# A change to a kernel

A Trainium2 kernel in raw Bass. Each change is traced through the code before it is run; then its result is given, and at the end why.

## The inputs

From the reference program:

~~~python
D_MODEL = 1024
BATCH = 1
SEQ = 256
DEPTH = 2
N_MIXERS = 2
N_META = 16
GDN_HEADS = 8
GDN_HEAD_DIM = 128
GDN_WIDTH = GDN_HEADS * GDN_HEAD_DIM
GDN_CONV = 4
CHUNK = 64
META_PAD = (-N_META) % CHUNK
SC_WIDTH = D_MODEL
SC_CONV = 3
D_FF = 2816
FFN_CONV = 3
N_LAYERS_A = (DEPTH + 1) // 2
N_LAYERS_B = DEPTH // 2
ALPHA = (2.0 * DEPTH) ** 0.25
BETA_INIT = (8.0 * DEPTH) ** -0.25
LN_EPS = 1e-5
RMS_EPS = 1e-6
L2_EPS = 1e-6
Q_BLOCK = 128
P_DIM = 256
MLA_HEADS = 8
MLA_NOPE = 64
MLA_ROPE = 32
MLA_V = 64
Q_LORA = 256
KV_LORA = 256
ROPE_BASE = 10000.0
SB_HEADS = 8
SB_DIM = 64
FOX_HEADS = 16
FOX_DIM = 64
D_FF_2 = ((-(-8 * D_MODEL // 3)) + 255) // 256 * 256
DEEPNORM_ALPHA = (2.0 * DEPTH) ** 0.25
DEEPNORM_BETA = (8.0 * DEPTH) ** -0.25
N_EVEN = (DEPTH + 1) // 2
N_ODD = DEPTH // 2
IN_A = Q_LORA + KV_LORA + MLA_ROPE
IN_B = 3 * SB_HEADS * SB_DIM
IN_C = 3 * FOX_HEADS * FOX_DIM + FOX_HEADS
MIX_A = MLA_HEADS * MLA_V + SB_HEADS * SB_DIM
def setup_inputs(seed=0):
    out = dict(first_inputs(seed))
    for name, value in second_inputs(seed + 1).items():
        if name != "x":
            out[name + "_2"] = value
    return out
def setup_inputs(seed=0):
    import zlib
    import numpy as np
    out = dict(_drawn_inputs(seed))
    spreads = {}
    factors = {'a_norm': 8.0, 'a_q_norm_2': 8.0, 'a_kv_norm_2': 8.0, 'ple_b_gate_2': 8.0}
    for name, (base, spread) in spreads.items():
        noise = np.random.default_rng([zlib.crc32(name.encode()), seed]).standard_normal(out[name].shape)
        drawn = base * np.exp(spread * noise) if base else spread * noise
        out[name] = __import__('jax').numpy.asarray(drawn.astype(out[name].dtype))
    for name, factor in factors.items():
        out[name] = (out[name] * factor).astype(out[name].dtype)
    return out
~~~

## The kernel

This version passes the check below. Parts that the changes do not touch are left out, as marked.

~~~python
from contextlib import ExitStack
import numpy as np
import concourse.bass as bass
from concourse import mybir
F32 = mybir.dt.float32
F32R = mybir.dt.float32r
ALU = mybir.AluOpType
ACT = mybir.ActivationFunctionType
AX = mybir.AxisListType.X
P = 128
D = 1024
KT = D // P
SEQ, META = 256, 16
L = SEQ + META
FF = 2816
FT = FF // P
# ... lines 17 to 21 left out
RING = 4
N_MIX, N_FFN0, N_B, N_FFN1 = SEQ + 6, SEQ + 4, SEQ + 2, SEQ
# ... lines 24 to 28 left out
U = {}
NU = 0
for _n, _c in _SIZES:
    U[_n] = NU
# ... lines 33 to 38 left out
for _n, _c in _PARAMS:
# ... lines 40 to 54 left out
DOWN_ORDER = [4, 5, 6, 7, 0, 1, 2, 3]
ROWS = ["a_out", "down0", "b_out", "down1", "m_out", "down2", "f_out", "down3"]
ROW_UNITS = [dict(_SIZES)[_n] for _n in ROWS]
ROW_BASE = {}
_at = 0
for _n, _c in zip(ROWS, ROW_UNITS):
    for _j in range(_c):
        ROW_BASE[U[_n] + _j] = _at + _j
    _at += _c
NEXT = ["up0", "b_in", "up1", "m_in", "up2", "gate0", "up3", "gate1"]
# ... lines 65 to 68 left out
X_SETS = ["h0", "gdn", "ln0", "ln1", "b", "ln2", "ln3", "x3", "att", "ln4", "ln5", "ple", "fox", "ln6", "ln7"]
X_HI_BEFORE, X_LO_BEFORE = {}, {}
# ... lines 71 to 77 stand in the diff
    names = ["gates", "decay1", "decay2", "decay3", "decay4", "mean", "ss_k", "rk"]
# ... lines 79 to 98 left out
def build(nc, w, h0, par, ca, cb, cs, pin, out):
    with ExitStack() as ctx:
        sems = {}
        def S(name):
            if name not in sems:
                sems[name] = ctx.enter_context(nc.semaphore(name))
            return sems[name]
        def sb(name, shape, dt=F32, where=ctx):
            return where.enter_context(nc.sbuf_tensor(name, shape, dt))
        raw = sb("raw", [P, RING, D])
        w_hi = sb("w_hi", [P, RING, D], F32R)
        w_lo = sb("w_lo", [P, RING, D], F32R)
        h = sb("h", [P, KT, L])
        r = sb("r", [P, KT, L])
        sq = sb("sq", [P, KT, L])
        x_hi = sb("x_hi", [P, KT, L], F32R)
        x_lo = sb("x_lo", [P, KT, L], F32R)
# ... lines 116 to 127 left out
        bank = [ctx.enter_context(nc.psum_tensor(f"bank{i}", [P, 512], F32)) for i in range(8)]
        acc, misc = bank[:4], bank[4:]
# ... lines 130 to 173 left out
        cv = sb("cv", [P, 2, N_MIX])
# ... lines 175 to 184 stand in the diff
        mask_r = sb("mask_r", [P, 2, P], F32R)
        stat = sb("stat", [P, 2, 3, 2])
        with ExitStack() as ffn:
            a_hi = sb("a_hi", [P, FT, N_FFN0], F32R, where=ffn)
# ... lines 189 to 194 stand in the diff
            c_hi = sb("c_hi", [P, 4, SEQ], F32R, where=att)
# ... lines 196 to 204 left out
        with ExitStack() as fox:
# ... lines 206 to 213 stand in the diff
            return (prob, probT)[j // 2][:, j % 2, 0:SEQ]
        def CBv(name, rows=slice(0, P)):
            return con_b[rows, CB[name]:CB[name] + dict(_CONST_B)[name]]
        block = ctx.enter_context(nc.Block())
# ... lines 218 to 223 stand in the diff
            return t.rearrange("p a (b two n) -> p a b two n", two=2, n=1 << lv)[:, :, :, side, :]
# ... lines 225 to 237 left out
        def one_head(base, hd, sign=0):
# ... lines 239 to 243 left out
        def _(sp):
            sp.dma_start(raw[:, 0, :], w[0]).then_inc(S("raw0"), 16)
            for half in range(2):
                sp.dma_start(h[:, 4 * half:4 * half + 4, :], h0[:, 4 * half:4 * half + 4, :]).then_inc(S(f"h0_in{half}"), 16)
# ... lines 248 to 262 left out
        def units(eng, u0, n, body):
            pre = RING if u0 < RING < n else 0
            full = (n - pre) // RING
            full = full if full > 1 else 0
# ... lines 267 to 272 left out
            for b in range(pre + full * RING, n):
# ... lines 274 to 277 left out
        def _(pe):
# ... lines 279 to 282 left out
            def three(o, wh, wl, xh, xl, first, last):
# ... lines 284 to 290 stand in the diff
                    for k in range(KT):
# ... lines 292 to 299 stand in the diff
                units(pe, u0 + (x_set is not None), n - (x_set is not None), body)
            def first_pair(u0, N, x_set, order, released):
                hi, lo = X_HI_BEFORE[x_set], X_LO_BEFORE[x_set]
                for i, k in enumerate(order):
                    c = slice(k * P, k * P + P)
                    for q, u in enumerate((u0, u0 + 1)):
                        if i == 0:
                            pe.wait_ge(S("lo_ready"), u + 1)
                            pe.wait_ge(S("acc_used"), released + q if released < u0 else u0)
                            pe.wait_ge(S("x_hi"), hi + 1)
                        elif q == 0:
                            pe.wait_ge(S("x_hi"), hi + i + 1)
                        o = acc[u % RING][:, 0:N]
                        mm = pe.matmul(o, w_hi[:, u % RING, c], x_hi[:, k, 0:N], start=(i == 0), stop=False)
                        if i == q == 0 and owed[0]:
                            mm.then_inc(S("unit_done"), 1)
                            owed[0] = 0
                        pe.matmul(o, w_lo[:, u % RING, c], x_hi[:, k, 0:N], start=False, stop=False)
                for i, k in enumerate(order):
                    pe.wait_ge(S("x_ready"), lo + i + 1)
                    c = slice(k * P, k * P + P)
                    for u in (u0, u0 + 1):
                        mm = pe.matmul(acc[u % RING][:, 0:N], w_hi[:, u % RING, c], x_lo[:, k, 0:N], start=False, stop=(i == KT - 1))
                        if i == KT - 1:
                            mm.then_inc(S("unit_done"), 1)
# ... lines 325 to 331 left out
            def mean_of_h(c, N):
                pe.wait_ge(S("h_sum"), c + 1)
                pe.matmul(misc[3][:, 0:N], C("ones"), hs[:, 0:N], start=True, stop=True).then_inc(S("h_mean"), 1)
            def row_stage(n, N, operand):
                u0, nk = U[ROWS[n]], ROW_UNITS[n]
                def parts(u, s, k, m):
                    c = slice(m * P, m * P + P)
                    xh, xl = operand(k, N)
                    return bank[m][:, 0:N], w_hi[:, s % RING, c], w_lo[:, s % RING, c], xh, xl
                def ready(u, k):
                    pe.wait_ge(S("lo_ready"), u + 1)
                    if nk == FT:
# ... lines 344 to 365 stand in the diff
                    mm = three(*parts(u0 + nk - 2, u0 + nk - 2, nk - 2, m), False, False)
                    if j == KT - 1:
                        mm.then_inc(S("unit_done"), 1)
                    three(*parts(u0 + nk - 1, u0 + nk - 1, nk - 1, m), False, True).then_inc(S("bank_done"), 1)
                owed[0] = 1
            def hidden(k, N):
# ... lines 372 to 377 stand in the diff
                mean_of_h(n + 1, N)
                panels(u0 + 24, 2 * FT - 24, N + 2)
                pe.wait_ge(S("hm_set"), n + 2)
            panels(U["ba"], 1, L, "h0")
# ... lines 382 to 610 left out
            row_stage(0, N_MIX, tile_of_x)
            ups(0, U["up0"], N_MIX)
            row_stage(1, N_FFN0, hidden)
            after_norm(1, U["b_in"], N_FFN0)
            panels(U["b_in"] + 2, 10, N_FFN0 + 2)
# ... lines 616 to 622 stand in the diff
                n = tiles // 2
                for j in range(n):
                    s = u0 + j
                    slot = s % RING
                    pe.wait_ge(S("lo_ready"), s + 1)
                    for i in range(2):
                        for kk in range(2):
                            k = 2 * j + kk
                            wc = slice(kk * 512, kk * 512 + 512)
                            tk = slice(i * P, i * P + P)
                            o = banks[i][:, 0:512]
                            f, l = k == 0, k == tiles - 1
                            pe.matmul(o, xh[:, k, tk], w_hi[:, slot, wc], start=f, stop=False)
                            pe.matmul(o, xl[:, k, tk], w_hi[:, slot, wc], start=False, stop=False)
                            mm = pe.matmul(o, xh[:, k, tk], w_lo[:, slot, wc], start=False, stop=l)
                    mm.then_inc(S("unit_done"), 1)
            def four(u, xh, xl, banks):
                slot = u % RING
# ... lines 641 to 686 left out
            def softmax_heads(n, base, scores, v):
                def score(hd):
                    if base + hd >= 2:
                        pe.wait_ge(S("sm_max"), base + hd - 1)
                    scores(hd).then_inc(S("sm_scores"), 1)
                def turn(hd):
                    g = base + hd
# ... lines 694 to 700 left out
                def times_v(hd):
                    g = base + hd
# ... lines 703 to 708 stand in the diff
                    pe.matmul(ob[rows, 0:256], v(0, hd), pT[:, 0:256], start=True, stop=False)
# ... lines 710 to 720 left out
            pe.wait_ge(S("acc_used"), U["m_out"])
# ... lines 722 to 765 left out
            row_stage(4, SEQ, tile_of_x)
            def ffn_and_ple(i, n, up, dn, proj, gate):
                ups(n - 1, up, SEQ)
                row_stage(n, SEQ, hidden)
                pe.wait_ge(S("p_split"), 1)
                pe.wait_ge(S("acc_used"), dn + 2)
                four(proj, p_hi[:, i], p_lo[:, i], proj_out(gate, 0))
                pe.wait_ge(S("acc_used"), dn + 4)
                four(proj + 1, p_hi[:, i], p_lo[:, i], proj_out(gate, 1))
                first_pair(gate, SEQ + 2, f"ln{n}", LAST_ORDER[n], dn + 5)
                variance(n, SEQ)
# ... lines 777 to 792 stand in the diff
            ffn_and_ple(1, 7, U["up3"], U["down3"], U["proj1"], U["gate1"])
        @block.scalar
        def _(act):
            A = nc.scalar.activation
            def loaded(u, s):
                slot = s % RING
                act.wait_ge(S(f"raw{slot}"), (u - slot) * 4 + 16 if not isinstance(u, int) else 16 * (u // RING + 1))
                return slot
            def row_mean(u, s):
                if s in ROW_BASE:
                    slot = loaded(u, s)
                    if ROW_BASE[s]:
                        act.wait_ge(S("w_mean"), u + (ROW_BASE[s] - s))
                    A(unused[:, :], raw[:, slot, :], ACT.Identity, scale=-1.0 / D, accum_out=negmean[:, slot:slot + 1]).then_inc(S("w_mean"), 1)
            def split(u, s):
                if s >= NU:
                    return
                slot = loaded(u, s)
                if s >= RING:
                    act.wait_ge(S("unit_done"), u - (RING - 1))
                if s in ROW_BASE:
                    act.wait_ge(S("w_mean"), u + (ROW_BASE[s] - s + 1))
                    A(w_hi[:, slot, :], raw[:, slot, :], ACT.Identity, bias=negmean[:, slot:slot + 1]).then_inc(S("hi_ready"), 1)
                else:
                    A(w_hi[:, slot, :], raw[:, slot, :], ACT.Copy).then_inc(S("hi_ready"), 1)
            def ahead(u, s):
                split(u + RING, s + RING)
                row_mean(u + (RING + 1), s + RING + 1)
            def layer_norm(n, N):
                u0, nk = U[ROWS[n]], ROW_UNITS[n]
                full = (nk - 8) // RING
# ... lines 824 to 851 left out
            def mean_read(c, N):
                act.wait_ge(S("h_mean"), c)
                A(hm[:, 0:N], misc[3][:, 0:N], ACT.Copy, scale=1.0 / D).then_inc(S("hm_set"), 1)
            x_hi_n = [0]
# ... lines 856 to 986 left out
            def up_phase(u0, N, conv):
                base = ups[0] * FT
                cbase = sum(up_conv[:ups[0]]) * FT
                def pair(u, s, j):
                    par = (s - u0) // 2 % 2
                    jb = j + base
                    M = N
                    act.wait_ge(S("unit_done"), u + 1)
                    ahead(u, s)
                    act.wait_ge(S("ffn_tu"), jb + 1)
                    if conv is not None:
                        M = N - 2
                        A(cv[:, par, 0:M], tu[:, par, 0:M], ACT.Copy, scale=par_col(conv, j * 3)).then_inc(S("ffn_tap0"), 1)
                        act.wait_ge(S("ffn_taps"), j + (cbase + 1))
                        A(sl[:, par, 0:M], cv[:, par, 0:M], ACT.Silu, bias=wbs[:, par:par + 1]).then_inc(S("ffn_silu"), 1)
                    else:
                        A(sl[:, par, 0:M], tu[:, par, 0:M], ACT.Silu, bias=tu[:, par, N:N + 1]).then_inc(S("ffn_silu"), 1)
                    act.wait_ge(S("unit_done"), u + 2)
                    ahead(u + 1, s + 1)
                    act.wait_ge(S("ffn_product"), jb + 1)
                    A(at(a_hi, j, slice(0, M)), av[:, par, 0:M], ACT.Copy).then_inc(S("a_hi"), 1)
# ... lines 1008 to 1013 left out
                with act.Fori(0, 3) as i:
                    for b in range(2):
                        pair(i * RING + (u0 + 24 + 2 * b), u0 + 24 + 2 * b, i * 2 + (12 + b))
                for j in range(18, FT):
                    pair(u0 + 2 * j, u0 + 2 * j, j)
# ... lines 1019 to 1022 left out
            def b_tile(u, s, j):
# ... lines 1024 to 1026 left out
                A(av[:, 0, 0:N_FFN0], tu[:, 0, 0:N_FFN0], ACT.Identity, bias=tu[:, 0, N_FFN0:N_FFN0 + 1]).then_inc(S("b_c"), 1)
# ... lines 1028 to 1044 stand in the diff
            act.wait_ge(S("con_b_in"), 16)
# ... lines 1046 to 1048 left out
            A(p_hi[:, :, :, :], p_raw[:, :, :, :], ACT.Copy).then_inc(S("p_hi"), 1)
            deviation(3, SEQ)
            for j in range(5):
                u = U["m_in"] + j
                act.wait_ge(S("unit_done"), u + 1)
                ahead(u, u)
                if j < 4:
                    act.wait_ge(S("acc_used"), u + 1)
                    A(sq[:, j, 0:SEQ], smx[:, j, 0:SEQ], ACT.Square, bias=smx[:, j, SEQ:SEQ + 1]).then_inc(S("c_sq"), 1)
            for k in range(KT):
                act.wait_ge(S("ln_scaled"), k + 1)
                A(x_hi[:, k, 0:SEQ], r[:, k, 0:SEQ], ACT.Identity, bias=par_col("ln_b3", k)).then_inc(S("x_hi"), 1)
# ... lines 1061 to 1156 left out
                    o_high(hd // 2 - 1, 4, 8 + hd - 1)
# ... lines 1158 to 1163 stand in the diff
                up_phase(up, SEQ, None)
                layer_norm(n, SEQ)
                for j in range(2):
                    u = proj + j
                    act.wait_ge(S("unit_done"), u + 1)
                    if i == 1 and j == 0:
                        act.wait_ge(S("ple_h"), KT)
                    for m in range(4):
                        a = A(pp[:, 4 * j + m, :], proj_out(gate, j)[m], ACT.Copy)
# ... lines 1173 to 1175 left out
                for m in range(KT):
                    u = gate + m
                    act.wait_ge(S("unit_done"), u + 1)
# ... lines 1179 to 1192 stand in the diff
            ahead(u, u)
            for j in range(16):
                u = U["f_qk"] + j
                act.wait_ge(S("unit_done"), u + 1)
                o, g = acc[u % RING], 2 * (j % 8)
# ... lines 1198 to 1200 left out
                else:
                    A(k_f[0:64, g, :], o[0:64, 0:SEQ], ACT.Copy)
                    A(k_f[64:128, g + 1, :], o[64:128, 0:SEQ], ACT.Copy).then_inc(S("f_hi"), 1)
# ... lines 1204 to 1210 stand in the diff
            A(fl[0:16, 1, :], fl[0:16, 1, :], ACT.Exp, scale=-1.0).then_inc(S("f_act"), 1)
            act.wait_ge(S("f_act"), 2)
# ... lines 1213 to 1218 stand in the diff
                for j in range(4):
# ... lines 1220 to 1227 stand in the diff
            ffn_and_ple(1, 7, U["up3"], U["down3"], U["proj1"], U["gate1"])
        @block.vector
        def _(dve):
            V = nc.vector
            x_hi_n = [0]
# ... lines 1233 to 1237 left out
            def split(u, s):
                if s >= NU:
                    return
                slot = s % RING
                dve.wait_ge(S("hi_ready"), u + 1)
                if s in ROW_BASE:
                    V.scalar_tensor_tensor(out=w_lo[:, slot, :], in0=raw[:, slot, :], scalar=negmean[:, slot:slot + 1], in1=w_hi[:, slot, :].bitcast(F32), op0=ALU.add, op1=ALU.subtract).then_inc(S("lo_ready"), 1)
                else:
                    V.tensor_tensor(w_lo[:, slot, :], raw[:, slot, :], w_hi[:, slot, :].bitcast(F32), ALU.subtract).then_inc(S("lo_ready"), 1)
            def ahead(u, s):
                split(u + RING - 1, s + RING - 1)
            def x_low(src, N, step):
                for k in range(0, KT, step):
                    x_hi_n[0] += 1
                    dve.wait_ge(S("x_hi"), x_hi_n[0] + 0)
                    a = V.tensor_tensor(x_lo[:, k:k + step, 0:N], src[:, k:k + step, 0:N], x_hi[:, k:k + step, 0:N].bitcast(F32), ALU.subtract)
                    a.then_inc(S("x_ready"), step)
            def layer_norm(n, N, off):
                u0, nk = U[ROWS[n]], ROW_UNITS[n]
                full = (nk - 6) // RING
# ... lines 1258 to 1270 left out
                V.tensor_tensor(x_lo[:, :, N:N + 1], prm[:, g0:g0 + 8].unsqueeze(2), x_hi[:, :, N:N + 1].bitcast(F32), ALU.subtract)
                def low(j):
                    m = LAST_ORDER[n][j]
                    dve.wait_ge(S("x_hi"), x_hi_n[0] + j + 1)
                    V.scalar_tensor_tensor(out=x_lo[:, m, 0:N], in0=r[:, m, 0:N], scalar=par_col(f"ln_g{n}", m), in1=x_hi[:, m, 0:N].bitcast(F32), op0=ALU.mult, op1=ALU.subtract).then_inc(S("x_ready"), 1)
                for j, m in enumerate(LAST_ORDER[n]):
                    dve.wait_ge(S("bank_done"), KT * n + j + 1)
                    V.scalar_tensor_tensor(out=r[:, m, 0:N], in0=h[:, m, off:off + N], scalar=ALPHA, in1=bank[m][:, 0:N], op0=ALU.mult, op1=ALU.add
                                           ).then_inc(S("acc_used"), 1 if j < KT - 1 else nk - KT + 1)
                    if j >= 1:
                        low(j - 1)
# ... lines 1282 to 1287 stand in the diff
                V.memset(rstd[:, N:N + 1], 1.0).then_inc(S("ln_rstd"), 1)
                dve.wait_ge(S("ln_rstd"), n + 1)
            def times_rstd(o, u, s, N):
                dve.wait_ge(S("unit_done"), u + 1)
                return V.tensor_tensor(o[:, 0:N + 1], acc[s % RING][:, 0:N + 1], rstd[:, 0:N + 1], ALU.mult)
# ... lines 1293 to 1322 left out
                dve.sem_inc(S("acc_used"), 1)
# ... lines 1324 to 1327 left out
            dve.sem_inc(S("acc_used"), 1)
# ... lines 1329 to 1533 left out
            for i in range(2):
                x_hi_n[0] += 4
                dve.wait_ge(S("x_hi"), x_hi_n[0])
                V.tensor_tensor(x_lo[:, 4 * i:4 * i + 4, PART[1]], r[:, 4 * i:4 * i + 4, PART[1]], x_hi[:, 4 * i:4 * i + 4, PART[1]].bitcast(F32), ALU.subtract).then_inc(S("x_ready"), 4)
            ups = [0]
            def up_phase(u0, N, conv):
                base = ups[0] * FT
                cbase = sum(up_conv[:ups[0]]) * FT
                def pair(u, s, j):
                    par = (s - u0) // 2 % 2
                    M = N - 2 if conv is not None else N
                    t, gate = tu[:, par, :], tg[:, par, :]
                    times_rstd(t, u, s, N).then_inc(S("ffn_tu"), 1)
                    dve.wait_ge(S("ffn_tu"), j + (base + 1))
                    dve.sem_inc(S("acc_used"), 1)
                    if conv is not None:
# ... lines 1550 to 1561 stand in the diff
                    dve.wait_ge(S("ffn_tg"), j + (base + 1))
                    dve.sem_inc(S("acc_used"), 1)
                    dve.wait_ge(S("ffn_silu"), j + (base + 1))
# ... lines 1565 to 1585 stand in the diff
                V.scalar_tensor_tensor(out=c, in0=tg[:, 0, 0:N], scalar=tg[:, 0, N:N + 1], in1=av[:, 0, 0:N], op0=ALU.add, op1=ALU.mult).then_inc(S("b_cx"), 1)
                dve.wait_ge(S("b_cx"), j + 1)
                link(V.tensor_scalar(y, c[:, 0:N_B], par_col("b_conv", j * 3), None, ALU.mult))
# ... lines 1589 to 1594 stand in the diff
                V.scalar_tensor_tensor(out=r[:, j, 0:N_B], in0=tg[:, 1, 2:N], scalar=tg[:, 1, N:N + 1], in1=y, op0=ALU.add, op1=ALU.mult).then_inc(S("b_done"), 1)
                ahead(u + 2, s + 2)
# ... lines 1597 to 1604 stand in the diff
            dve.wait_ge(S("p_hi"), 1)
            V.tensor_tensor(p_lo[:, :, :, :], p_raw[:, :, :, :], p_hi[:, :, :, :].bitcast(F32), ALU.subtract).then_inc(S("p_split"), 1)
# ... lines 1607 to 1619 left out
            dve.wait_ge(S("x_ready"), X_LO_BEFORE["x3"])
            for j in range(5):
                u = U["m_in"] + j
                if j < 4:
                    times_rstd(smx[:, j, :], u, u, SEQ).then_inc(S("acc_used"), 1)
                    for k in (2 * j, 2 * j + 1):
                        V.scalar_tensor_tensor(out=r[:, k, 0:SEQ], in0=r[:, k, 0:SEQ], scalar=par_col("ln_g3", k), in1=rstd[:, 0:SEQ], op0=ALU.mult, op1=ALU.mult).then_inc(S("ln_scaled"), 1)
                else:
# ... lines 1628 to 1631 left out
                    dve.wait_ge(S("rope_in"), 1)
# ... lines 1633 to 1639 stand in the diff
                V.scalar_tensor_tensor(out=x_lo[:, k, 0:SEQ], in0=r[:, k, 0:SEQ], scalar=par_col("ln_b3", k), in1=x_hi[:, k, 0:SEQ].bitcast(F32), op0=ALU.add, op1=ALU.subtract).then_inc(S("x_ready"), 1)
            for j in range(2):
# ... lines 1642 to 1644 left out
                for m in range(2):
                    c = 2 * j + m
                    V.scalar_tensor_tensor(out=normed(c), in0=smx[:, c, 0:SEQ], scalar=smx[:, c, SEQ:SEQ + 1], in1=sd, op0=ALU.add, op1=ALU.mult).then_inc(S("c_normed"), 1)
            for j in range(8):
                u = U["m_sbqk"] + j
                o, g = acc[u % RING], 2 * (j % 4)
# ... lines 1651 to 1658 left out
                V.scalar_tensor_tensor(out=lo[odd, g + 1, :], in0=o[64:128, 0:SEQ], scalar=c, in1=hi[64:128, g + 1, :].bitcast(F32), op0=ALU.mult, op1=ALU.subtract).then_inc(S("acc_used"), 1)
# ... lines 1660 to 1673 left out
                dve.sem_inc(S("acc_used"), 1)
# ... lines 1675 to 1701 left out
            def o_low(m, ob):
                x_hi_n[0] += 1
                dve.wait_ge(S("x_hi"), x_hi_n[0])
                V.tensor_tensor(x_lo[:, ob + m, 0:SEQ], acc[m % 4][:, 0:SEQ], x_hi[:, ob + m, 0:SEQ].bitcast(F32), ALU.subtract).then_inc(S("o_split"), 1)
            softmax_heads(8, 0, 96.0 ** -0.5, CBv("mla_mask"), 0)
            for hd in range(8):
# ... lines 1708 to 1710 left out
                V.scalar_tensor_tensor(out=prob[:, hd % 2, :], in0=misc[hd % 4][:, 0:384], scalar=0.0, in1=smx[:, hd % 4, :], op0=ALU.max, op1=ALU.add).then_inc(S("sb_rem"), 1)
# ... lines 1712 to 1715 left out
            dve.sem_inc(S("x_ready"), KT)
            layer_norm(4, SEQ, 0)
            def ffn_and_ple(i, n, up, dn, proj, gate):
                up_phase(up, SEQ, None)
# ... lines 1720 to 1725 stand in the diff
                    t, g = tu[:, m % 2, :], sl[:, m % 2, 0:SEQ]
                    dve.wait_ge(S("acc_used"), u)
# ... lines 1728 to 1741 stand in the diff
                o, g = acc[u % RING], 2 * (j % 8)
# ... lines 1743 to 1749 left out
                V.scalar_tensor_tensor(out=lo[even, g, :], in0=o[0:64, 0:SEQ], scalar=c, in1=hi[0:64, g, :].bitcast(F32), op0=ALU.mult, op1=ALU.subtract)
                V.scalar_tensor_tensor(out=lo[odd, g + 1, :], in0=o[64:128, 0:SEQ], scalar=c, in1=hi[64:128, g + 1, :].bitcast(F32), op0=ALU.mult, op1=ALU.subtract).then_inc(S("acc_used"), 1)
# ... lines 1752 to 1757 left out
            for j in range(8):
                ahead(U["f_v"] + j, U["f_v"] + j)
                if j == 4:
                    dve.wait_ge(S("dn_hi"), 1)
                    V.tensor_tensor(dn[32:48, :], fl[0:16, 4, :], dn[0:16, :].bitcast(F32), ALU.subtract).then_inc(S("dn_ready"), 1)
            softmax_heads(16, 8, 1.0, CBv("fox_mask"), 0)
            dve.wait_ge(S("o_split"), 16)
            dve.sem_inc(S("x_ready"), KT)
# ... lines 1766 to 1768 left out
        def _(pool):
            pool.sem_inc(S("a_ready"), 2)
            G = nc.gpsimd
# ... lines 1772 to 1788 left out
            def add_up(c, j, N):
                if j:
                    pool.wait_ge(S("h_added"), 7 * c + j)
                a = G.tensor_tensor(hs[:, 0:N], (hs if j else h[:, 0])[:, 0:N], h[:, j + 1, 0:N], ALU.add)
                a.then_inc(S("h_added"), 1)
                if j == KT - 2:
                    pool.wait_ge(S("h_added"), 7 * c + 7)
                    pool.sem_inc(S("h_sum"), 1)
            def centre(c, j, N):
                if j == 0:
                    pool.wait_ge(S("hm_set"), c + 1)
                G.tensor_tensor(h[:, j, 0:N], h[:, j, 0:N], hm[:, 0:N], ALU.subtract).then_inc(S("h_centred"), 1)
            def centre_all(c, N):
                for j in range(KT - 1):
                    add_up(c, j, N)
                for j in range(KT):
                    centre(c, j, N)
            def low_parts(i, n, N, M):
                for j in range(FT):
# ... lines 1808 to 1810 left out
                    if j == KT // 2:
# ... lines 1812 to 1819 stand in the diff
                pool.wait_ge(S(f"h0_in{half}"), 16)
            for j in range(KT - 1):
                add_up(0, j, L)
            pool.wait_ge(S("con_in"), 16)
            pool.wait_ge(S("con_g_in"), 16)
            G.tensor_copy(masks[:, 0, :], C("ident"))
            G.tensor_copy(masks[:, 1, :], C("causal"))
            G.tensor_copy(pick[:, :], C("pick"))
            G.tensor_copy(masks[:, 2, :], C("meta")).then_inc(S("masks_set"), 1)
            for j in range(HEADS_A):
                pool.wait_ge(S("kqv_silu"), j + 1)
                G.tensor_tensor(sq[:, j, :], kqv[:, j, :], kqv[:, j, :], ALU.mult).then_inc(S("k_squared"), 1)
            def pack(i, j0):
                G.tensor_copy(packed[:, i, :].rearrange("p (a n) -> p a n", a=8), kqv[:, j0:j0 + 8, CHUNK[0]]).then_inc(S("packed"), 1)
            pack(0, 0)
            was_read(pool, "ss_k")
            def square_q(j):
                pool.wait_ge(S("kqv_silu"), 8 + j + 1)
                G.tensor_tensor(sq[:, j, :], kqv[:, 8 + j, :], kqv[:, 8 + j, :], ALU.mult).then_inc(S("q_squared"), 1)
# ... lines 1839 to 1862 left out
            G.memset(q_sl[:, :, :].bitcast(F32), 0.0).then_inc(S("q_sl_zero"), 1)
            for k in range(KT):
                pool.wait_ge(S("ln_scaled"), k + 1)
                G.tensor_scalar(h[:, k, 0:SEQ], r[:, k, 0:SEQ], par_col("ln_b3", k), None, ALU.add).then_inc(S("ln_h"), 1)
            pool.wait_ge(S("ln_h"), KT * 4)
            centre_all(4, SEQ)
            for n in range(2):
                squares(4 + 2 * n, SEQ)
                low_parts(2 + n, 4 + 2 * n, SEQ, SEQ)
                squares(5 + 2 * n, SEQ)
# ... lines 1873 to 1879 stand in the diff
                        add_up(6, j, SEQ)
                    pool.wait_ge(S("x_ready"), X_LO_BEFORE["ple"] + KT)
                    for j in range(KT):
                        centre(6, j, SEQ)
def _constants():
# ... lines 1885 to 1888 left out
    full = f
# ... lines 1890 to 1923 left out
    for hd in range(16):
# ... lines 1925 to 1928 left out
def _stream(v):
# ... lines 1930 to 1934 left out
    def panels(name, m, first=0, step=1):
        for j in range(m.shape[1] // P):
            panel(U[name] + first + step * j, m[:, j * P:j * P + P])
# ... lines 1938 to 2016 left out
def kernel(**inputs):
# ... lines 2018 to 2020 left out
    tokens = np.concatenate([v["meta"], v["x"][0]], 0)
# ... lines 2022 to 2037 left out
~~~

## The check

Each version is built for the chip and then run in the instruction-level simulator with its race detector on. The run must end, and the outputs must be finite and agree with the reference within bounds. A version can fail by a data race, a semaphore race, a deadlock, NaN or inf, wrong values, a read of memory that it has not written, or a refusal by the build. The simulator fills memory that was never written with NaN and refuses most reads of bytes that still belong to an earlier tile.

## Change 1, to the kernel above

~~~diff
--- before.py
+++ after.py
@@ -71,7 +71,7 @@
 _hi = _lo = 0
 for _n in X_SETS:
     X_HI_BEFORE[_n], X_LO_BEFORE[_n] = _hi, _lo
-    _hi += 4 if _n in ("h0", "b", "ple") else 8
+    _hi += 4 if _n == "h0" else 8
     _lo += 8
 LEVELS = (4, 5, 6)
 def _bank_uses():
@@ -175,10 +175,10 @@
         sl = sb("sl", [P, 2, N_MIX])
         av = sb("av", [P, 2, N_MIX])
         con_b = sb("con_b", [P, NCB])
-        p_raw = sb("p_raw", [P, 2, 2, SEQ])
         p_hi = sb("p_hi", [P, 2, 2, SEQ], F32R)
         p_lo = sb("p_lo", [P, 2, 2, SEQ], F32R)
         smx = sb("smx", [P, 4, 384])
+        p_raw = smx[:, :, :].rearrange("p a n -> p (a n)")[:, 0:1024].rearrange("p (i k n) -> p i k n", i=2, k=2)
         prob = sb("prob", [P, 2, 384])
         probT = sb("probT", [P, 2, 384])
         sel_r = sb("sel_r", [P, 16 * P], F32R)
@@ -189,6 +189,9 @@
             a_lo = sb("a_lo", [P, FT, N_FFN0], F32R, where=ffn)
             tu = sb("tu", [P, 2, L], where=ffn)
             tg = sb("tg", [P, 2, L], where=ffn)
+        with ExitStack() as mix:
+            yb_hi = sb("yb_hi", [P, KT, N_B], F32R, where=mix)
+            yb_lo = sb("yb_lo", [P, KT, N_B], F32R, where=mix)
         with ExitStack() as ple:
             pp = sb("pp", [P, KT, SEQ], where=ple)
         with ExitStack() as att:
@@ -206,8 +209,10 @@
             q_f = sb("q_f", [P, 16, SEQ], F32R, where=fox)
             k_f = sb("k_f", [P, 16, SEQ], F32R, where=fox)
             k_fl = sb("k_fl", [P, 16, SEQ], F32R, where=fox)
-            v_f = sb("v_f", [P, 2, 2, 512], where=fox)
             dn = sb("dn", [P, SEQ], F32R, where=fox)
+            yp_hi = sb("yp_hi", [P, KT, SEQ], F32R, where=fox)
+            yp_lo = sb("yp_lo", [P, KT, SEQ], F32R, where=fox)
+            v_f = sq[:, :, :].rearrange("p a n -> p (a n)")[:, 0:2048].rearrange("p (i g n) -> p i g n", i=2, g=2)
         fl = r[:, 0:5, 0:SEQ]
         up_conv = [1, 1, 0, 0]
         def normed(j):
@@ -218,6 +223,9 @@
         def proj_out(gate, j):
             pair = (misc[2], misc[3]) if j == 0 else (acc[(gate + 2) % RING], acc[(gate + 3) % RING])
             return [pair[m // 2][:, (m % 2) * SEQ:(m % 2) * SEQ + SEQ] for m in range(4)]
+        def v_banks(g):
+            first = U["f_v"] + 2 * g
+            return [acc[first % RING], acc[(first + 1) % RING]]
         def blocks(t, lv, side):
             return t.rearrange("p (b two n) -> p b two n", two=2, n=1 << lv)[:, :, side, :]
         def group_blocks(t, lv, side):
@@ -284,7 +292,7 @@
                 pe.matmul(o, wh, xh, start=first, stop=False)
                 pe.matmul(o, wh, xl, start=False, stop=False)
                 return pe.matmul(o, wl, xh, start=False, stop=last)
-            def panels(u0, n, N, x_set=None):
+            def panels(u0, n, N, x_set=None, x=(x_hi, x_lo)):
                 def body(u, s, j, x_before=None):
                     slot = s % RING
                     start_unit(u, s)
@@ -292,8 +300,8 @@
                         if x_before is not None:
                             pe.wait_ge(S("x_ready"), x_before + k + 1)
                         c = slice(k * P, k * P + P)
-                        mm = three(acc[slot][:, 0:N], w_hi[:, slot, c], w_lo[:, slot, c], x_hi[:, k, 0:N],
-                                   x_lo[:, k, 0:N], k == 0, k == KT - 1)
+                        mm = three(acc[slot][:, 0:N], w_hi[:, slot, c], w_lo[:, slot, c], x[0][:, k, 0:N],
+                                   x[1][:, k, 0:N], k == 0, k == KT - 1)
                     mm.then_inc(S("unit_done"), 1)
                 if x_set is not None:
                     body(u0, u0, 0, X_LO_BEFORE[x_set])
@@ -344,22 +352,27 @@
                         pe.wait_ge(S("a_ready"), k + (FT * (n // 2) + 3))
                     else:
                         pe.wait_ge(S("x_ready"), k + (X_LO_BEFORE[("gdn", "b", "att", "fox")[n // 2]] + 1))
-                def one(u, s, k, first):
+                def one(u, s, k):
                     ready(u, k)
                     for m in DOWN_ORDER:
-                        if first and m == 0:
-                            pe.wait_ge(S("acc_used"), u0)
-                        mm = three(*parts(u, s, k, m), first, False)
+                        mm = three(*parts(u, s, k, m), False, False)
                     mm.then_inc(S("unit_done"), 1)
-                for k in range(2):
-                    one(u0 + k, u0 + k, k, k == 0)
-                full = (nk - 6) // RING
+                for k in range(3):
+                    ready(u0 + k, k)
+                    for m in DOWN_ORDER[:4]:
+                        three(*parts(u0 + k, u0 + k, k, m), k == 0, False)
+                pe.wait_ge(S("acc_used"), u0)
+                for k in range(3):
+                    for m in DOWN_ORDER[4:]:
+                        mm = three(*parts(u0 + k, u0 + k, k, m), k == 0, False)
+                    mm.then_inc(S("unit_done"), 1)
+                full = (nk - 7) // RING
                 if full:
                     with pe.Fori(0, full) as i:
                         for b in range(RING):
-                            one(i * RING + (u0 + 2 + b), u0 + 2 + b, i * RING + (2 + b), False)
-                for k in range(2 + RING * full, nk - 2):
-                    one(u0 + k, u0 + k, k, False)
+                            one(i * RING + (u0 + 3 + b), u0 + 3 + b, i * RING + (3 + b))
+                for k in range(3 + RING * full, nk - 2):
+                    one(u0 + k, u0 + k, k)
                 ready(u0 + nk - 2, nk - 2)
                 ready(u0 + nk - 1, nk - 1)
                 for j, m in enumerate(LAST_ORDER[n]):
@@ -372,6 +385,8 @@
                 return at(a_hi, k, slice(0, N)), at(a_lo, k, slice(0, N))
             def tile_of_x(k, N):
                 return x_hi[:, k, 0:N], x_lo[:, k, 0:N]
+            def tile_of_y(k, N):
+                return yb_hi[:, k, 0:N], yb_lo[:, k, 0:N]
             def ups(n, u0, N):
                 after_norm(n, u0, N)
                 panels(u0 + 2, 22, N + 2)
@@ -616,7 +631,7 @@
             mean_of_h(2, N_FFN0)
             panels(U["b_in"] + 12, 12, N_FFN0 + 2)
             pe.wait_ge(S("hm_set"), 3)
-            row_stage(2, N_B, tile_of_x)
+            row_stage(2, N_B, tile_of_y)
             ups(2, U["up1"], N_B)
             row_stage(3, SEQ, hidden)
             def tokens(u0, tiles, xh, xl, banks):
@@ -703,6 +718,8 @@
                     pe.wait_ge(S("sm_turned_copied"), g + 1)
                     rows = slice(64 * (hd % 2), 64 * (hd % 2) + 64)
                     ob = acc[(hd // 2) % 4]
+                    if hd == 0:
+                        pe.wait_ge(S("acc_used"), U["f_out"] if base else U["m_out"])
                     if hd % 2 == 0 and hd >= 8:
                         pe.wait_ge(S("o_split"), o_base[0] + hd // 2 - 3)
                     pT = probT[:, g % 2, :]
@@ -777,16 +794,16 @@
                 pe.wait_ge(S("acc_used"), gate)
                 panels(gate + 2, 6, SEQ + 2)
             ffn_and_ple(0, 5, U["up2"], U["down2"], U["proj0"], U["gate0"])
-            panels(U["f_f"], 1, SEQ, "ple")
-            panels(U["f_qk"], 16, SEQ)
-            mean_of_h(6, SEQ)
+            panels(U["f_f"], 1, SEQ, "ple", (yp_hi, yp_lo))
+            panels(U["f_qk"], 16, SEQ, None, (yp_hi, yp_lo))
             for g in range(2):
-                pe.wait_ge(S("acc_used"), U["f_v"] + 4 * g)
-                tokens(U["f_v"] + 4 * g, KT, x_hi, x_lo, acc)
+                pe.wait_ge(S("acc_used"), U["f_v"] + 2 * g - 2)
+                tokens(U["f_v"] + 4 * g, KT, yp_hi, yp_lo, v_banks(g))
+                if g == 0:
+                    mean_of_h(6, SEQ)
             pe.wait_ge(S("dn_ready"), 1)
             pe.wait_ge(S("sel_set"), 1)
             pe.wait_ge(S("hm_set"), 7)
-            pe.wait_ge(S("acc_used"), U["f_out"])
             o_base[0] = 8
             softmax_heads(16, 8, scores_fox, lambda i, hd: v_f[:, i, hd // 8, (hd % 8) * 64:(hd % 8) * 64 + 64])
             row_stage(6, SEQ, tile_of_x)
@@ -1028,17 +1045,20 @@
                 ahead(u, s)
                 act.wait_ge(S("unit_done"), u + 2)
                 ahead(u + 1, s + 1)
+                if j:
+                    yb_high(j - 1)
                 act.wait_ge(S("unit_done"), u + 3)
                 ahead(u + 2, s + 2)
+            def yb_high(k):
+                act.wait_ge(S("b_done"), k + 1)
+                A(yb_hi[:, k, 0:N_B], r[:, k, 0:N_B], ACT.Copy).then_inc(S("x_hi"), 1)
             deviation(1, N_FFN0)
             for q in range(8):
                 b_tile(U["b_in"] + 3 * q, U["b_in"] + 3 * q, q)
                 if q == 4:
                     mean_read(2, N_FFN0)
-            act.wait_ge(S("b_done"), 8)
-            for k in range(4):
-                A(x_hi[:, 2 * k:2 * k + 2, 0:N_B], r[:, 2 * k:2 * k + 2, 0:N_B], ACT.Copy).then_inc(S("x_hi"), 1)
-            x_hi_n[0] += 4
+            yb_high(7)
+            x_hi_n[0] += 8
             layer_norm(2, N_B)
             up_phase(U["up1"], N_B, "f_conv1")
             layer_norm(3, SEQ)
@@ -1158,6 +1178,9 @@
             o_high(3, 4, 16)
             x_hi_n[0] += 8
             layer_norm(4, SEQ)
+            def y_copy(k):
+                act.wait_ge(S("ple_h"), k + 1)
+                A(yp_hi[:, k, 0:SEQ], h[:, k, 0:SEQ], ACT.Copy).then_inc(S("x_hi"), 1)
             def ffn_and_ple(i, n, up, dn, proj, gate):
                 if i == 0:
                     A(sel_r[:, :].rearrange("p (a n) -> p a n", a=16), CBv("sel").unsqueeze(2).to_broadcast([P, 16, P]), ACT.Copy).then_inc(S("sel_set"), 1)
@@ -1179,14 +1202,14 @@
                     if m >= 2:
                         act.wait_ge(S("ple_h"), KT * i + m - 1)
                     ahead(u, u)
+                    if i == 0 and m >= 2:
+                        y_copy(m - 2)
                     act.wait_ge(S("gate_t"), KT * i + m + 1)
                     A(sl[:, m % 2, 0:SEQ], tu[:, m % 2, 0:SEQ], ACT.Sigmoid, bias=wbs[:, m % 2:m % 2 + 1]).then_inc(S("gate_s"), 1)
             ffn_and_ple(0, 5, U["up2"], U["down2"], U["proj0"], U["gate0"])
-            act.wait_ge(S("ple_h"), KT)
-            act.wait_ge(S("unit_done"), U["gate0"] + 8)
-            for k in range(4):
-                A(x_hi[:, 2 * k:2 * k + 2, 0:SEQ], h[:, 2 * k:2 * k + 2, 0:SEQ], ACT.Copy).then_inc(S("x_hi"), 1)
-            x_hi_n[0] += 4
+            for k in range(KT - 2, KT):
+                y_copy(k)
+            x_hi_n[0] += KT
             u = U["f_f"]
             act.wait_ge(S("unit_done"), u + 1)
             A(fl[0:16, 0, :], acc[u % RING][0:16, 0:SEQ], ACT.Identity, bias=prm[0:16, PC["b_f"]:PC["b_f"] + 1]).then_inc(S("acc_used"), 1)
@@ -1204,7 +1227,6 @@
                     A(k_f[64:128, g, :], o[0:64, 0:SEQ], ACT.Copy)
                     A(k_f[0:64, g + 1, :], o[64:128, 0:SEQ], ACT.Copy).then_inc(S("f_read"), 1)
                 ahead(u, u)
-            mean_read(6, SEQ)
             act.wait_ge(S("acc_used"), U["f_f"] + 1)
             A(fl[0:16, 1, :], fl[0:16, 0, :], ACT.Abs).then_inc(S("f_act"), 1)
             act.wait_ge(S("f_act"), 1)
@@ -1213,6 +1235,7 @@
             A(fl[0:16, 1, :], fl[0:16, 1, :], ACT.Ln, bias=1.0).then_inc(S("f_act"), 1)
             for g in range(2):
                 if g == 1:
+                    mean_read(6, SEQ)
                     act.wait_ge(S("dcum"), 1)
                     act.wait_ge(S("fox_zero"), 1)
                     A(dn[0:16, :], fl[0:16, 4, :], ACT.Copy).then_inc(S("dn_hi"), 1)
@@ -1220,8 +1243,9 @@
                     u = U["f_v"] + 4 * g + j
                     act.wait_ge(S("unit_done"), u + 1)
                     ahead(u, u)
-                A(v_f[:, 0, g, :], acc[0][:, :], ACT.Copy).then_inc(S("acc_used"), 2)
-                A(v_f[:, 1, g, :], acc[1][:, :], ACT.Copy).then_inc(S("acc_used"), 2)
+                act.wait_ge(S("acc_used"), U["f_v"] + 4 * g)
+                for half in range(2):
+                    A(v_f[:, half, g, :], v_banks(g)[half][:, :], ACT.Copy).then_inc(S("acc_used"), 2)
             softmax_heads(16, 8, 0)
             x_hi_n[0] += 8
             layer_norm(6, SEQ)
@@ -1282,6 +1306,8 @@
                 low(KT - 1)
                 x_hi_n[0] += KT
                 ahead(u0 + nk - 1, u0 + nk - 1)
+                if n not in (5, 7):
+                    ahead(u0 + nk, u0 + nk)
             def one_over(n, N):
                 dve.wait_ge(S("ln_std"), n + 1)
                 V.reciprocal(rstd[:, 0:N], std[:, 0, 0:N])
@@ -1550,12 +1576,13 @@
                         c = cv[:, par, 0:M]
                         total = fsum[:, bass.ds(j + ups[0] * FT, 1)] if not isinstance(j, int) else fsum[:, j + ups[0] * FT:j + ups[0] * FT + 1]
                         V.tensor_tensor(wbs[:, par:par + 1], t[:, N:N + 1], total, ALU.mult)
-                        ahead(u, s)
+                        if s > u0:
+                            ahead(u, s)
                         dve.wait_ge(S("ffn_tap0"), j + (cbase + 1))
                         V.scalar_tensor_tensor(out=c, in0=t[:, 1:N - 1], scalar=par_col(conv, j * 3 + 1), in1=c, op0=ALU.mult, op1=ALU.add).then_inc(S("ffn_tap1"), 1)
                         dve.wait_ge(S("ffn_tap1"), j + (cbase + 1))
                         V.scalar_tensor_tensor(out=c, in0=t[:, 2:N], scalar=par_col(conv, j * 3 + 2), in1=c, op0=ALU.mult, op1=ALU.add).then_inc(S("ffn_taps"), 1)
-                    else:
+                    elif s > u0:
                         ahead(u, s)
                     ahead(u + 1, s + 1)
                     times_rstd(gate, u + 1, s + 1, N).then_inc(S("ffn_tg"), 1)
@@ -1565,21 +1592,28 @@
                     dve.wait_ge(S("a_ready"), j + (base + 1))
                     V.scalar_tensor_tensor(out=av[:, par, 0:M], in0=gate[:, N - M:N], scalar=gate[:, N:N + 1], in1=sl[:, par, 0:M], op0=ALU.add, op1=ALU.mult).then_inc(S("ffn_product"), 1)
                 one_over(2 * ups[0], N)
-                with dve.Fori(0, 9) as i:
+                for j in range(2):
+                    pair(u0 + 2 * j, u0 + 2 * j, j)
+                with dve.Fori(0, 8) as i:
                     for b in range(2):
-                        pair(i * RING + (u0 + 2 * b), u0 + 2 * b, i * 2 + b)
+                        pair(i * RING + (u0 + 4 + 2 * b), u0 + 4 + 2 * b, i * 2 + (2 + b))
                 for j in range(18, FT):
                     pair(u0 + 2 * j, u0 + 2 * j, j)
                 ups[0] += 1
             layer_norm(0, N_MIX, OFF_MIX)
             up_phase(U["up0"], N_MIX, "f_conv0")
             layer_norm(1, N_FFN0, 2)
+            def y_low(k):
+                x_hi_n[0] += 1
+                dve.wait_ge(S("x_hi"), x_hi_n[0])
+                V.tensor_tensor(yb_lo[:, k, 0:N_B], r[:, k, 0:N_B], yb_hi[:, k, 0:N_B].bitcast(F32), ALU.subtract).then_inc(S("x_ready"), 1)
             def b_tile(u, s, j):
                 c, y, N = cv[:, 0, 0:N_FFN0], cv[:, 1, 0:N_B], N_FFN0
                 times_rstd(tu[:, 0, :], u, s, N).then_inc(S("b_tc"), 1)
                 dve.wait_ge(S("b_tc"), j + 1)
                 dve.sem_inc(S("acc_used"), 1)
-                ahead(u, s)
+                if j:
+                    ahead(u, s)
                 link(times_rstd(tg[:, 0, :], u + 1, s + 1, N))
                 dve.sem_inc(S("acc_used"), 1)
                 dve.wait_ge(S("b_c"), j + 1)
@@ -1589,6 +1623,8 @@
                 for n in (1, 2):
                     link(V.scalar_tensor_tensor(out=y, in0=c[:, n:n + N_B], scalar=par_col("b_conv", j * 3 + n), in1=y, op0=ALU.mult, op1=ALU.add))
                 ahead(u + 1, s + 1)
+                if j:
+                    y_low(j - 1)
                 link(times_rstd(tg[:, 1, :], u + 2, s + 2, N))
                 dve.sem_inc(S("acc_used"), 1)
                 dve.wait_ge(S("ln_h"), KT + j + 1)
@@ -1597,8 +1633,7 @@
             one_over(1, N_FFN0)
             for q in range(8):
                 b_tile(U["b_in"] + 3 * q, U["b_in"] + 3 * q, q)
-            dve.wait_ge(S("b_done"), 8)
-            x_low(r, N_B, 2)
+            y_low(7)
             layer_norm(2, N_B, 2)
             up_phase(U["up1"], N_B, "f_conv1")
             layer_norm(3, SEQ, 2)
@@ -1633,7 +1668,8 @@
                     rope(rope_t[rope_rows, 0, :], sl[:, 1, :]).then_inc(S("rope_in"), 1)
                     dve.wait_ge(S("rope_in"), 2)
                     V.tensor_copy(k_m[rope_rows, :, :], rope_t[rope_rows, 0, :].unsqueeze(1).to_broadcast([32, 8, SEQ])).then_inc(S("k_rope"), 1)
-                ahead(u, u)
+                if j:
+                    ahead(u, u)
             for k in range(KT):
                 x_hi_n[0] += 1
                 dve.wait_ge(S("x_hi"), x_hi_n[0])
@@ -1720,6 +1756,7 @@
                 layer_norm(n, SEQ, 0)
                 for j in range(2):
                     ahead(proj + j, proj + j)
+                ahead(gate, gate)
                 one_over(n, SEQ)
                 for m in range(KT):
                     u = gate + m
@@ -1728,14 +1765,15 @@
                     times_rstd(t, u, u, SEQ).then_inc(S("acc_used"), 1)
                     dve.wait_ge(S("acc_used"), u + 1)
                     V.tensor_tensor(wbs[:, m % 2:m % 2 + 1], t[:, SEQ:SEQ + 1], par_col(f"ple_b{i}", m), ALU.add).then_inc(S("gate_t"), 1)
-                    ahead(u, u)
+                    if m:
+                        ahead(u, u)
                     dve.wait_ge(S("gate_s"), KT * i + m + 1)
                     dve.wait_ge(S("ln_h"), KT * n + m + 1)
                     link(V.tensor_tensor(g, g, pp[:, m, :], ALU.mult))
                     V.tensor_tensor(h[:, m, 0:SEQ], h[:, m, 0:SEQ], g, ALU.add).then_inc(S("ple_h"), 1)
                 dve.wait_ge(S("ple_h"), KT * (i + 1))
             ffn_and_ple(0, 5, U["up2"], U["down2"], U["proj0"], U["gate0"])
-            x_low(h, SEQ, 2)
+            x_hi_n[0] += KT
             ahead(U["f_f"], U["f_f"])
             for j in range(16):
                 u = U["f_qk"] + j
@@ -1812,8 +1850,8 @@
                         pool.wait_ge(S("ln_h"), KT * (n + 1))
                     pool.wait_ge(S("a_hi"), j + (i * FT + 1))
                     G.tensor_tensor(a_lo[:, j, 0:M], av[:, j % 2, 0:M], a_hi[:, j, 0:M].bitcast(F32), ALU.subtract).then_inc(S("a_ready"), 1)
-                    if KT // 2 <= j < KT // 2 + KT - 1:
-                        add_up(2 * i + 1, j - KT // 2, N)
+                    for a in range(2 * j - KT, min(2 * j - KT + 2, KT - 1)) if KT // 2 <= j < KT else ():
+                        add_up(2 * i + 1, a, N)
                     if 13 <= j < 13 + KT:
                         centre(2 * i + 1, j - 13, N)
             for half in range(2):
@@ -1873,7 +1911,9 @@
                 for k in range(KT):
                     keep(5 + 2 * n, k, SEQ)
                 if n == 0:
-                    pool.wait_ge(S("ple_h"), KT)
+                    for k in range(KT):
+                        pool.wait_ge(S("x_hi"), X_HI_BEFORE["ple"] + k + 1)
+                        G.tensor_tensor(yp_lo[:, k, 0:SEQ], h[:, k, 0:SEQ], yp_hi[:, k, 0:SEQ].bitcast(F32), ALU.subtract).then_inc(S("x_ready"), 1)
                     G.memset(k_fl[:, :, :].bitcast(F32), 0.0)
                     G.memset(dn[:, :].bitcast(F32), 0.0).then_inc(S("fox_zero"), 1)
                     for j in range(KT - 1):
~~~

### Trace

1. Hunks in order.
- `_hi` becomes 8 for "b" and "ple".
- `p_raw` becomes a view of `smx`.
- New `yb_hi`/`yb_lo` (stack `mix`) and `yp_hi`/`yp_lo` (stack `fox`). `v_f` becomes a view of `sq`.
- `v_banks` is added, and `panels` gets an operand pair.
- `row_stage` runs three units on banks 4-7, then on banks 0-3.
- `tile_of_y` feeds row 2.
- In `times_v`, a wait on `acc_used` at hd 0. f_f, f_qk and f_v read yp, and `mean_of_h(6)` moves between the v groups.
- ACT: `yb_high`, `y_copy`, a moved `mean_read(6)`, an `acc_used` wait before the v copies.
- DVE: one more `ahead` in `layer_norm`, skipped first ones later, `y_low`, and the up loop split 2 + 8 trips.
- Pool: two `add_up` per trip, and `yp_lo`.

2. Counts. For "b", ACT increments `x_hi` once per `yb_high`: q=1..7 give k=0..6, then `yb_high(7)`, 8 in all. DVE's `y_low` advances `x_hi_n` 8 times and `x_ready` by 8. For "ple", `y_copy` runs for m=2..7 (k=0..5) and then 6 and 7, again 8. Pool gives 8 to `x_ready`, and DVE adds KT to its local count. All agree with the table.

3. Where does mix lie? `a_hi` is 22*260*4 = 22880 bytes, and yb_hi plus yb_lo is 2*8*258*4 = 16512, inside `a_hi` if the stacks share a base. Could down0 still be reading `a_hi`? `yb_high(0)` waits `b_done` 1, which follows b_in units issued after down0 on PE. tu starts at 45760, clear of it. up1 writes `a_hi` only after `unit_done` of up1, past the row stage that reads yb. Closed.

4. Can b_tile lock? ACT at tile j: `ahead(u+1)` splits unit u+5 at `unit_done` u+2, then `yb_high(j-1)` waits `b_done` j, from the previous DVE tile. DVE has already run `ahead(u+1)` before `y_low(j-1)`, so PE and ACT have their weights. At j=7 the same holds, and the last pair runs after the loop. Column 258 of x_hi, which b_in reads (262 columns), is rewritten by layer norm 2 only after `yb_high(7)`, thus after `b_done` 8. No cycle.

5. fox layout: `q_f` 0-16384, `k_f` to 32768, `k_fl` to 49152, `dn` to 50176, `yp_hi` to 58368, `yp_lo` to 66560. `y_copy` runs during gate0, while `pp` (0-8192), `tu` (45760-47936) and `tg` (to 50112) exist. Does yp_hi touch them? 50176 is above 50112, so no. k_fl and dn do overlap tu and tg, but the memsets follow `x_hi` "ple"+8, hence `ple_h` 8, after the last reads of tu and pp. The build total cannot be formed; fox grows 8192 and p_raw frees 4096.

6. `y_copy(k)` reads h after `ple_h` k+1. Pool's yp_lo waits `x_hi` for the same k and reads the same h. Pool's centring then waits `x_ready` ple+KT, which its own eight subtracts bring, and each of those followed ACT's copy. So h is not altered under a reader. PE's f_f waits `x_ready` per k. Dtypes and engines are legal: SBUF only on Pool, F32R outputs.

7. p_raw over smx: 1024 of 1536 floats. ACT reads it for p_hi; DVE waits `p_hi`, reads it for p_lo, and only then writes smx in m_in. The DMA that fills it is left out, as are any earlier uses of smx.

8. v_f over sq: 2048 of 2176 floats, F32 as before. The last earlier reader is the squares of norm 5 on Pool, before gate0 ends. The next writer is the squares of norm 6, after row 6 and so after the softmax reads. Closed on the printed lines.

9. v banks. g=0 uses acc[f_v%4] and acc[(f_v+1)%4], last held by units f_v-4 and f_v-3. PE waits `acc_used` f_v-2, which covers both. g=1 uses the other two, held by f_v-2 and f_v-1, at `acc_used` f_v. Could ACT's +2 satisfy either wait early? ACT first waits `acc_used` f_v+4g, so for g=0 the DVE increments are all in. Totals: f_v, f_v+4, f_v+8 = f_out. PE writes and ACT reads are in different banks. No PSUM collision and no mixed increments.

10. `mean_of_h(6)` after g=0 needs `h_sum` 7 from Pool, which depends on h and its own adds. ACT reads it at the head of g=1, having passed the four units of g=0. PE waits `hm_set` 7 before softmax, so misc[3] is free. The f_out wait moved to `times_v(0)`, the first use of acc and v_f. Do the early scores see complete q and k? `dn_ready` follows `dn_hi`, and both follow the f_qk work on DVE and ACT, whose queues are FIFO by the Trainium skill's PSUM page. The bank choice of `scores_fox` is left out. For base 0 the new wait repeats one already passed at m_out.

11. row_stage. Units k=0,1,2 need `lo_ready` u0+3, the split from DVE `ahead(u0-1)`. ACT's split of u0+2 waits `unit_done` u0-1, so nothing waits on the delayed unit u0. In the up phase the last pair does `ahead(u+1)` before its second `acc_used`; in b_in the `acc_used` comes first, then `ahead(u+2)`. Neither needs row units done. Each bank gets start at k=0 and stop at nk-1. nk=22: full=3, k=3..14, then 15..19, then the last two. nk=8: 3..5, then 6,7. Slots match, since s%4 is invariant over a trip.

12. Extra DVE `ahead(u0+nk)` splits u0+nk+3 and waits for ACT's split at `unit_done` u0+nk, the owed increment on the first matmul of `first_pair`. That matmul needs `acc_used` and the first `x_hi`, both given before DVE reaches this point; `low(7)` is also issued. Is any split duplicated or lost? Norms 0,2,4,6 lead to up phases that skip s==u0, norm 1 to b_tile j=0 skipped, norm 3 to m_in j=0 skipped. For 5 and 7, proj, proj+1 and `ahead(gate)` run, with m=0 skipped; that one needs `unit_done` gate, given by proj+1. The up loop covers 0,1, then 2..17, then 18..21, 22 in all. ACT's position of its matching `ahead` is left out, but nothing printed makes it depend on DVE's `one_over`.

13. Pool `add_up`: j=4..7 give a=0,1; 2,3; 4,5; 6, seven adds, after the `ln_h` wait at j=4 and before centring at 13. Each add after the first waits the previous count.

14. Weighing: no fault was found. The riskiest access is `yp_hi` written during gate0, closed by the offset 50176 against tg's end 50112 and by `act.wait_ge(S("ple_h"), k + 1)`; next the v banks, closed by `acc_used` f_v+2g-2. What remains is space in fox and the unprinted DMA of p_raw. The forecast is a pass.

Verdict before the run: it passes the check (chance of passing: 80 in 100).

### Result

The version passed the check.

## Why change 1 passed

A near version failed with a data race:

~~~text
RaceCondition: Single-core race (core 0)
READ(raw) without proper synchronization with prior op WRITE(raw) that updates raw0 to 864, but this READ only waited on raw0 >= 848. The prior op is SDMA packets on HWDGE queue of SP (qSPDynamicHW) engines 0,1,2,3,4,5,6,7,8,9,10,11,12,13,14,15 (#214 on engine 0).
Prior Instruction I-74 :  SP DMACopy out=[dt.float32@raw_set:[[4096, 128], [1, 1024]], R64[SP_bcreg0_lo:SP_bcreg0_hi]] in=[dt.float32@w_set:R[SP_tmp_72][[1024, 128], [1, 1024]], R64[SP_bcreg0_lo:SP_bcreg0_hi]] queue=qSPDynamicHW mode=Copy oob_is_err=True cce_op=AluOpType.bypass single_packet=False ant_dge_precooked=True  update:S[raw0]+=16
[cut]
~~~

From that version to this one:

~~~diff
--- before.py
+++ after.py
@@ -1669,5 +1669,6 @@
                     dve.wait_ge(S("rope_in"), 2)
                     V.tensor_copy(k_m[rope_rows, :, :], rope_t[rope_rows, 0, :].unsqueeze(1).to_broadcast([32, 8, SEQ])).then_inc(S("k_rope"), 1)
-                ahead(u, u)
+                if j:
+                    ahead(u, u)
             for k in range(KT):
                 x_hi_n[0] += 1
~~~

The easiest place to break is the count of DVE weight splits. The change makes `layer_norm` end with `if n not in (5, 7):` and `ahead(u0 + nk, u0 + nk)`. For `n` = 3 that already does the first m_in split, unit m_in+3. The m_in loop must then skip it, and `if j:` before `ahead(u, u)` does so.

The near version lacks that `if j:`. At `j` = 0 it splits m_in+3 a second time and adds an extra `lo_ready`. The split waits only on `hi_ready` for its unit, which is already met, so the repeat reads `raw` again in the same slot. The first split's `lo_ready` likely let SP refill that slot; SP's waits are left out.

The message shows the rest: the READ of `raw` waited for 848 on `raw0`, the load of the 53rd unit of slot 0, while the SP DMA that brings it to 864 loads the next unit of that slot, four units on. The printed part of the message does not name the reader. The repeated split is likely it; a later split of `raw`, overtaken because of the surplus `lo_ready`, would follow from the same fault. It is not PE, which of the weights reads only `w_hi` and `w_lo`.

The rule is in the code: each unit is split once, with one `lo_ready`. That a DMA's data has landed once the full increment of its semaphore has arrived comes from the Trainium skill's DMA page.

On a chip. No chip run of this version is shown, and a pass in the simulator leaves that open.

The trace in hindsight. The forecast was right. Step 12 decided it: it asked whether a split is "duplicated or lost" and matched norm 3 to the skipped m_in `j` = 0, which is the one line by which the near version differs. Recounted and agreeing: `tg` ends at 50112 and `yp_hi` starts at 50176; the up loop gives 2 + 16 + 4 = 22 pairs; `add_up` gives seven adds. Steps 7, 8, 10 and 12 rest in part on left-out lines: the `p_raw` DMA, the earlier users of `sq`, the banks of `scores_fox`, and ACT's matching `ahead`. The pass settles the space total and, for the checker only, these doubts.

To carry over. When a prefetch step is moved from the head of several phases into the shared end of the phase before, list every phase that follows and check that each drops its own first step where the shared end does it, and keeps it where the shared end leaves it out, so that every unit is split and counted exactly once.
